# A change to a kernel

A Trainium2 kernel in Tile. Each change is traced through the code before it is run; then its result is given, and at the end why.

## The inputs

From the reference program:

~~~python
D_MODEL = 1024
BATCH = 1
SEQ = 256
DEPTH = 2
CHUNK = 64
D_MIX = D_MODEL
CONV_GROUPS = 8
CONV_GROUP_DIM = 64
W_CONV = CONV_GROUPS * CONV_GROUP_DIM
CONV_K = 3
LRU_HEADS = 8
LRU_HEAD_DIM = 64
W_LRU = LRU_HEADS * LRU_HEAD_DIM
LRU_CONV_K = 4
RG_C = 8.0
D_IN_TOT = 3 * W_CONV + 2 * W_LRU
D_FF = 3584
N_EXPERTS = 8
TOP_K = 2
N_DENSE = (DEPTH + 1) // 2
N_MOE = DEPTH // 2
EPS = 1e-6
kernel_name = "hybrid_shortconv_rglru_moe_trunk"
_drawn_inputs = setup_inputs
def setup_inputs(seed: int = 0) -> dict:
    key = jax.random.key(seed)
    ks = jax.random.split(key, 24)
    f32 = jnp.float32
    nrm = lambda k, shape, fan_in: jax.random.normal(k, shape, f32) * (fan_in ** -0.5)
    u = jax.random.uniform(ks[11], (DEPTH, W_LRU), f32, minval=0.9, maxval=0.999)
    a0 = u ** (1.0 / RG_C)
    lam = jnp.log(a0) - jnp.log1p(-a0)
    return {
        "x": jax.random.normal(ks[0], (BATCH, SEQ, D_MODEL), f32),
        "norm_mix": 1.0 + 0.02 * jax.random.normal(ks[1], (DEPTH, D_MODEL), f32),
        "norm_ffn": 1.0 + 0.02 * jax.random.normal(ks[2], (DEPTH, D_MODEL), f32),
        "norm_final": 1.0 + 0.02 * jax.random.normal(ks[3], (D_MODEL,), f32),
        "w_in": nrm(ks[4], (DEPTH, D_MODEL, D_IN_TOT), D_MODEL),
        "conv_w": nrm(ks[5], (DEPTH, CONV_K, W_CONV), CONV_K),
        "lru_conv_w": nrm(ks[6], (DEPTH, LRU_CONV_K, W_LRU), LRU_CONV_K),
        "lru_conv_b": 0.02 * jax.random.normal(ks[7], (DEPTH, W_LRU), f32),
        "lru_wa": nrm(ks[8], (DEPTH, LRU_HEADS, LRU_HEAD_DIM, LRU_HEAD_DIM), LRU_HEAD_DIM),
        "lru_ba": 0.02 * jax.random.normal(ks[9], (DEPTH, W_LRU), f32),
        "lru_wx": nrm(ks[10], (DEPTH, LRU_HEADS, LRU_HEAD_DIM, LRU_HEAD_DIM), LRU_HEAD_DIM),
        "lru_bx": 0.02 * jax.random.normal(ks[12], (DEPTH, W_LRU), f32),
        "lru_lambda": lam,
        "w_out": nrm(ks[13], (DEPTH, D_MIX, D_MODEL), D_MIX),
        "ffn_w_gate": nrm(ks[14], (N_DENSE, D_MODEL, D_FF), D_MODEL),
        "ffn_w_up": nrm(ks[15], (N_DENSE, D_MODEL, D_FF), D_MODEL),
        "ffn_w_down": nrm(ks[16], (N_DENSE, D_FF, D_MODEL), D_FF),
        "w_router": nrm(ks[17], (N_MOE, D_MODEL, N_EXPERTS), D_MODEL),
        "moe_w_gate": nrm(ks[18], (N_MOE, N_EXPERTS, D_MODEL, D_FF), D_MODEL),
        "moe_w_up": nrm(ks[19], (N_MOE, N_EXPERTS, D_MODEL, D_FF), D_MODEL),
        "moe_w_down": nrm(ks[20], (N_MOE, N_EXPERTS, D_FF, D_MODEL), D_FF),
    }
def setup_inputs(seed=0):
    import zlib
    import numpy as np
    out = dict(_drawn_inputs(seed))
    spreads = {}
    factors = {'norm_final': 8.996, 'lru_ba': 26.99, 'lru_bx': 8.0}
    for name, (base, spread) in spreads.items():
        noise = np.random.default_rng([zlib.crc32(name.encode()), seed]).standard_normal(out[name].shape)
        drawn = base * np.exp(spread * noise) if base else spread * noise
        out[name] = __import__('jax').numpy.asarray(drawn.astype(out[name].dtype))
    for name, factor in factors.items():
        out[name] = (out[name] * factor).astype(out[name].dtype)
    return out
~~~

## The kernel

This version passes the check below. Parts that the changes do not touch are left out, as marked.

~~~python
from contextlib import ExitStack
import concourse.bass as bass
import concourse.tile as tile
from concourse import mybir
from concourse._compat import with_exitstack
F32 = mybir.dt.float32
F16 = mybir.dt.float16
I32 = mybir.dt.int32
AF = mybir.ActivationFunctionType
OP = mybir.AluOpType
PSUM = bass.MemoryType.PSUM
P = 128
T = 256
D = 1024
KD = D // P
NE = 8
NG = 14
CAP = 80
EPS = 1e-6
SX = 16.0
SY = 4.0
SW = 256.0
IN_SCALE = 1.0 / (SX * SW)
OUT_SCALE = 1.0 / (SY * SW)
RAW = 11
SPLIT = 9
MOE = 28 + 3 * NG
SPARE = (("gw", "ig"), ("a", "th"), ("cs", "r"))
LEAD = (7.0, 3.0)
FIRST_SPARE = MOE + 9 + RAW
_SMALL = {}
_n = 0
for _name, _w in (("nm", 16), ("nf", 16), ("nl", 8), ("cw", 24), ("lw", 32), ("lb", 8), ("ba", 8),
                  ("bx", 8), ("lam", 8), ("wr", 64)):
    _SMALL[_name] = (_n, _n + _w)
    _n += _w
NSMALL = _n
NORMS = 40
@with_exitstack
def trunk(ctx: ExitStack, tc: tile.TileContext, x, w, small, gates, last, out):
    nc = tc.nc
    V, S, PE, G = nc.vector, nc.scalar, nc.tensor, nc.gpsimd
    const = ctx.enter_context(tc.tile_pool(name="const", bufs=1))
    rawp = ctx.enter_context(tc.tile_pool(name="rawp", bufs=RAW))
    spl = ctx.enter_context(tc.tile_pool(name="spl", bufs=SPLIT))
    wk = ctx.enter_context(tc.tile_pool(name="wk", bufs=1))
    pp = ctx.enter_context(tc.tile_pool(name="pp", bufs=4, space=PSUM))
    def t4(n, shape=(P, 4, T), dt=F32, **kw):
        return wk.tile(list(shape), dt, name=n, tag=n, **kw)
    def mm(shape=(P, 2, T), dt=F32):
        return pp.tile(list(shape), dt, name="mm", tag="mm", bufs=4)
    def acc(shape=(P, 2, T), dt=F32):
        return pp.tile(list(shape), dt, name="acc", tag="acc", bufs=4)
    xT = t4("xT", (P, KD, T))
    for k in range(0, KD, 2):
        nc.sync.dma_start(xT[:, k:k + 2], x[:, k:k + 2])
    sm = const.tile([P, NSMALL], F32, name="sm")
    nc.sync.dma_start(sm[:, :NORMS], small[:, :NORMS])
    par = {n: sm[:, a:b] for n, (a, b) in _SMALL.items()}
    raw, parts = {}, {}
    state = {"loaded": 0, "split": 0, "experts": False}
    NT = w.shape[0]
    def load(upto):
        while state["loaded"] < min(upto, NT, NT if state["experts"] else FIRST_SPARE):
            i = state["loaded"]
            at = i - FIRST_SPARE
            if 0 <= at < len(SPARE):
                raw[i] = [(slice(j * 1024, (j + 1) * 1024), t4(n, (P, 1024))) for j, n in enumerate(SPARE[at])]
            else:
                t = rawp.tile([P, 2048], F32, name="raw")
                raw[i] = [(sl, t[:, sl]) for sl in pieces(i)]
            for sl, t in raw[i]:
                nc.sync.dma_start(t, w[i][:, sl])
            state["loaded"] += 1
    def pieces(i):
        n = 2 if i in (0, NT - 2, NT - 1) else 1
        return [slice(j * 2048 // n, (j + 1) * 2048 // n) for j in range(n)]
    def split_pieces(r, t, step=2048):
        for sl, src in r:
            n = sl.stop - sl.start
            for k in range(0, n, step):
                to = slice(sl.start + k, sl.start + min(k + step, n))
                yield t[:, 0, to], t[:, 1, to], src[:, k:min(k + step, n)]
    def heads(r, t, step=2048):
        for hi, _, src in split_pieces(r, t, step):
            S.activation(hi, src, AF.Copy, scale=SW)
    def tails(r, t, step=2048):
        for hi, lo, src in split_pieces(r, t, step):
            V.scalar_tensor_tensor(lo, src, SW, hi, op0=OP.mult, op1=OP.subtract)
    def split_tile(i, r):
        t = spl.tile([P, 2, 2048], F16, name="hl")
        for piece in split_pieces(r, t):
            hi, lo, src = piece
            S.activation(hi, src, AF.Copy, scale=SW)
            V.scalar_tensor_tensor(lo, src, SW, hi, op0=OP.mult, op1=OP.subtract)
        parts[i] = [t[:, 0], t[:, 1]]
    def whole(i):
        return i >= MOE and (i - MOE) % 6 == 5
    def split(upto):
        while state["split"] < min(upto, NT):
            i = state["split"]
            load(i + 1)
            if whole(i):
                parts[i] = [t[:, k:k + D] for _, t in raw.pop(i) for k in range(0, t.shape[1], D)]
            else:
                split_tile(i, raw.pop(i))
            state["split"] += 1
            load(i + 1 + RAW)
    def gate_weights(l):
        t = t4("gw", (P, 2, 4, P))
        nc.sync.dma_start(t, gates[:, l])
        return t
    load(3)
    nc.sync.dma_start(sm[:, NORMS:], small[:, NORMS:])
    load(4)
    gw = {0: gate_weights(0)}
    load(RAW)
    jp = const.tile([P, P], I32, name="jp")
    G.iota(jp, pattern=[[1, P]], base=0, channel_multiplier=-1)
    identf = const.tile([P, P], F32, name="identf")
    V.tensor_scalar(identf, jp, 0.0, None, op0=OP.is_equal)
    onesf = const.tile([P, 1], F32, name="onesf")
    V.memset(onesf, 1.0)
    early = const.tile([P, 1], F32, name="early")
    S.activation(early, onesf, AF.Sqrt)
    nsp = const.tile([P, 8], F32, name="nsp")
    psp = const.tile([P, 8], F32, name="psp")
    lws = const.tile([P, 32], F32, name="lws")
    wrg = const.tile([P, KD, NE], F32, name="wrg")
    def constants():
        lam = par["lam"]
        lt = const.tile([P, 6, 8], F32, name="lt")
# ... lines 133 to 150 left out
    nrm = {}
    def squares(ssq, sqs):
        V.tensor_tensor(sqs[0], sqs[0], sqs[1], op=OP.add)
        V.tensor_tensor(sqs[0][:, 0:2], sqs[0][:, 0:2], sqs[0][:, 2:4], op=OP.add)
        V.tensor_tensor(ssq, sqs[0][:, 0], sqs[0][:, 1], op=OP.add)
    def rows(sqs):
        ms = acc((P, 2))
        for n, sq in enumerate(sqs):
            for c in range(2):
                PE.matmul(ms[:, c:c + 1], sq[:, c * P:(c + 1) * P], onesf, start=(n == 0 and c == 0),
                          stop=(n == len(sqs) - 1), skip_group_check=True)
        sd = wk.tile([P, 2], F32, name="sd", bufs=2)
        r = wk.tile([P, 2], F32, name="rn", bufs=2)
        V.tensor_scalar(sd, ms, 1.0 / (D * SX * SX), EPS / (SX * SX), op0=OP.mult, op1=OP.add)
        S.activation(sd, sd, AF.Sqrt)
        V.reciprocal(r, sd)
        return r, sd
    def spread(cols, o):
        for c in range(2):
            PE.transpose(o[:, c * P:(c + 1) * P], cols[:, c:c + 1].to_broadcast([P, P]), identf)
    def limited(sd):
        sdl = wk.tile([P, 2], F32, name="sdl", bufs=2)
        rl = wk.tile([P, 2], F32, name="rl", bufs=2)
        V.tensor_scalar(sdl, sd, 1.0 / (8.0 * SX), None, op0=OP.max)
        V.reciprocal(rl, sdl)
        o = mm((P, T))
        spread(rl, o)
        rs = wk.tile([P, T], F32, name="rs", bufs=2)
        S.activation(rs, o, AF.Copy)
        nrm["rs"], nrm["sdl"] = rs, sdl
    def chunk(h, k, gcol, scale):
        xs = wk.tile([P, T], F32, name="xs", bufs=2)
        V.scalar_tensor_tensor(xs, xT[:, k], gcol[:, k:k + 1], scale, op0=OP.mult, op1=OP.mult)
        S.activation(h[:, 0, k], xs, AF.Copy)
        V.tensor_tensor(h[:, 1, k], xs, h[:, 0, k], op=OP.subtract)
# ... lines 186 to 199 left out
    def residual(accs, gcol):
        sqs = [t4("uc"), t4("r")]
        h = t4("h", (P, 2, KD, T), F16)
        for d in range(KD):
            V.scalar_tensor_tensor(xT[:, d], accs[d // 2][:, d % 2], OUT_SCALE, xT[:, d], op0=OP.mult, op1=OP.add)
            chunk(h, d, gcol, nrm["rs"])
            S.activation(sqs[d // 4][:, d % 4], xT[:, d], AF.Square)
        got = {}
        def sums():
            ssq = wk.tile([P, T], F32, name="ssq")
            squares(ssq, sqs)
            r, sd = rows([ssq])
            q = wk.tile([P, 2], F32, name="q", bufs=2)
            V.scalar_tensor_tensor(q, r, IN_SCALE, nrm["sdl"], op0=OP.mult, op1=OP.mult)
            got["q"], got["sd"] = q, sd
        def finish():
            o = acc((P, T))
            spread(got["q"], o)
            nrm["rr"] = wk.tile([P, T], F32, name="rr", bufs=2)
            S.activation(nrm["rr"], o, AF.Copy)
            return got["sd"]
        return h, sums, finish
    def both(row):
        return row[:, None, :].to_broadcast([P, 2, T])
    def mm3(o, wt, cols, a_hi, a_lo, start, stop):
        PE.matmul(o, wt[0][:, cols], a_hi, start=start, stop=False, skip_group_check=True)
        PE.matmul(o, wt[0][:, cols], a_lo, start=False, stop=False, skip_group_check=True)
        PE.matmul(o, wt[1][:, cols], a_hi, start=False, stop=stop, skip_group_check=True)
    pos = {"t": 0}
    def take(n=1):
        i = pos["t"]
        pos["t"] += n
        return list(range(i, i + n))
    def proj(h, look):
        (i,) = take()
        split(i + 1)
        wt = parts.pop(i)
        o = mm()
        for k in range(KD):
            for c in range(2):
                mm3(o[:, c], wt, slice(k * 256 + c * P, k * 256 + (c + 1) * P), h[:, 0, k], h[:, 1, k],
                    start=(k == 0 and c == 0), stop=(k == KD - 1))
        split(i + 1 + look)
        return o
    def mixer(l, h, sums, finish, later):
# ... lines 245 to 254 left out
        uc = t4("uc")
# ... lines 256 to 269 left out
        ge = t4("ge")
# ... lines 271 to 278 left out
        if rr is not None:
            rr2 = wk.tile([P, T], F32, name="rr2")
            V.tensor_tensor(rr2, rr, rr, op=OP.mult)
        cs = t4("cs")
        def c_gate(s):
            o = proj(h, 2)
            sl = slice(2 * s, 2 * s + 2)
            if rr is not None:
                V.tensor_tensor(cs[:, sl], o, both(rr2), op=OP.mult)
            else:
                S.activation(cs[:, sl], o, AF.Copy, scale=IN_SCALE * IN_SCALE)
        c_gate(0)
        r, ig = t4("r"), t4("ig")
# ... lines 292 to 297 left out
        a, th = t4("a"), t4("th")
# ... lines 299 to 303 left out
        V.tensor_tensor(ig, ig, uc, op=OP.mult)
        V.scalar_tensor_tensor(th, a2, 1.0, th, op0=OP.add, op1=OP.mult)
# ... lines 306 to 308 left out
        V.tensor_tensor(th, th, ig, op=OP.mult)
        flat = lambda t: t.rearrange("p j t -> p (j t)")
        hs = t4("uc")
        V.tensor_tensor_scan(flat(hs), flat(a), flat(th), 0.0, op0=OP.mult, op1=OP.add)
        yb = wk.tile([P, 2, 4, T], F16, name="yb", tag="ge")
        yf = t4("r")
        V.scalar_tensor_tensor(yf, hs, SY, ge, op0=OP.mult, op1=OP.mult)
# ... lines 316 to 329 left out
        yc = wk.tile([P, 2, 4, T], F16, name="yc", tag="cs")
# ... lines 331 to 337 left out
        accs = [acc() for _ in range(4)]
        for n, kk in enumerate((4, 6, 0, 2)):
            (i,) = take()
            split(i + 1)
            wt = parts.pop(i)
            order = [(q, d) for q in range(2) for d in range(KD)]
            if n == 3:
                order = [(q, d) for d in range(KD) for q in range(2)]
            for q, d in order:
                y, k = (yb, kk + q - 4) if kk >= 4 else (yc, kk + q)
                mm3(accs[d // 2][:, d % 2], wt, slice(q * D + d * P, q * D + (d + 1) * P), y[:, 0, k], y[:, 1, k],
                    start=(n == 0 and q == 0 and d % 2 == 0), stop=(n == 3 and q == 1))
            split(i + 3)
        return accs
    def gate_up(ig, iu, h, n, between=None):
        if isinstance(iu, int) and iu < MOE:
            split(iu + 1)
        wts = [parts.pop(ig), parts.pop(iu)]
        if 4 * n <= 512:
            banks = [mm((P, 2, 2, n))]
            o = [[banks[0][:, a, c] for c in range(2)] for a in range(2)]
            first = {(0, 0)}
        else:
            banks = [mm((P, 2, n)) for _ in range(2)]
            o = [[banks[c][:, a] for c in range(2)] for a in range(2)]
            first = {(0, 0), (0, 1)}
        for a in range(2):
            for k in range(KD):
                for c in range(2):
                    mm3(o[a][c], wts[a], slice(k * 256 + c * P, k * 256 + (c + 1) * P), h(0, k), h(1, k),
                        start=(k == 0 and (a, c) in first), stop=(k == KD - 1))
            if a == 0 and between is not None:
                between()
        return banks
    def hidden(banks, n, hd, rr=None, tags=("ssq", "rr2")):
        for b, bank in enumerate(banks):
            if rr is not None:
                gu = wk.tile([P, 2, T], F32, name="gu", tag=("uc", "ge")[b])
                V.tensor_tensor(gu, bank, both(rr), op=OP.mult)
                bank, scale, sg, hf = gu, 1.0, gu[:, 0], gu[:, 1]
            else:
                shape = list(bank.shape[:1]) + list(bank.shape[2:])
                scale = IN_SCALE
                sg, hf = [wk.tile(shape, F32, name=f"sg{i}", tag=t) for i, t in enumerate(tags)]
            S.activation(sg, bank[:, 0], AF.Silu, scale=scale)
            if hd.dtype == F32:
                V.scalar_tensor_tensor(hd, bank[:, 1], scale * SY * SW, sg, op0=OP.mult, op1=OP.mult)
                continue
            V.scalar_tensor_tensor(hf, bank[:, 1], scale * SY, sg, op0=OP.mult, op1=OP.mult)
            sl = slice(0, 2) if len(banks) == 1 else b
            S.activation(hd[:, 0, sl], hf, AF.Copy)
            V.tensor_tensor(hd[:, 1, sl], hf, hd[:, 0, sl], op=OP.subtract)
        return hd
    def ffn(l, h, sums, finish, later):
        hh = lambda part, k: h[:, part, k]
        accs = []
        def down(g, i, hd):
            split(i + 1)
            wt = parts.pop(i)
            if g == 0:
                accs.extend(acc() for _ in range(4))
            order = [(c, d) for c in range(2) for d in range(KD)]
            if g == NG - 1:
                order = [(c, d) for d in range(KD) for c in range(2)]
            for c, d in order:
                mm3(accs[d // 2][:, d % 2], wt, slice(c * D + d * P, c * D + (d + 1) * P), hd[:, 0, c], hd[:, 1, c],
                    start=(g == 0 and c == 0 and d % 2 == 0), stop=(g == NG - 1 and c == 1))
        def space(g):
            return wk.tile([P, 2, 2, T], F16, name="hd", tag=("cs", "a", "th")[g % 3])
        waiting = []
        for g in range(NG):
            ig, iu, idn = take(3)
            banks = gate_up(ig, iu, hh, T, finish if g == 1 else None)
            split(idn + 1 + 3)
            if g == 0:
                sums()
                held = (banks, idn)
                continue
            if g == 1:
                waiting.append((0, held[1], hidden(held[0], T, space(0), nrm["rr"])))
                later()
            hd = hidden(banks, T, space(g), nrm["rr"])
            waiting.append((g, idn, hd))
            if 0 < g < NG - 1:
                down(*waiting.pop(0))
        while waiting:
            down(*waiting.pop(0))
        return accs
    def moe(l, accs, extra_load):
# ... lines 427 to 431 left out
        B = lambda n, *s, dt=F32: wk.tile([P, *s], dt, name=n)
        half = D // 2
        def yts(c, q):
            return xT[:, 4 * q + c:4 * q + c + 3:2]
        hg = wk.tile([P, 2, 2, D], F16, name="hg", tag="h")
        lg, slot, sel = B("lg", 2, NE), B("slot", 2, NE), B("sel", 2, NE, dt=F16)
        rS = B("rS", 2)
        def another(i, step):
            t = spl.tile([P, 2, 2048], F16, name="hl")
            parts[i] = [t[:, 0], t[:, 1]]
            return list(split_pieces(raw.pop(i), t, step))
        def head(piece):
            S.activation(piece[0], piece[2], AF.Copy, scale=SW)
        def tail(piece):
            V.scalar_tensor_tensor(piece[1], piece[2], SW, piece[0], op0=OP.mult, op1=OP.subtract)
        def routing():
# ... lines 448 to 451 left out
            ssq = wk.tile([P, T], F32, name="ssq")
            xg = [t4("uc"), t4("ge")]
            sqs = {}
            def residual_chunk(d):
                V.scalar_tensor_tensor(xT[:, d], accs[d // 2][:, d % 2], OUT_SCALE, xT[:, d], op0=OP.mult, op1=OP.add)
                for c in range(2):
                    PE.matmul(logit[:, c], xT[:, d, c * P:(c + 1) * P], wrg[:, d], start=(d == 0 and c == 0),
                              stop=(d == KD - 1), skip_group_check=True)
            def square(d):
                sqs[d] = ssq if d == 0 else wk.tile([P, T], F32, name="sq", tag=("xs", "rs", "rr")[d % 3], bufs=2)
                S.activation(sqs[d], xT[:, d], AF.Square)
            def add(d):
                V.tensor_tensor(ssq, ssq, sqs[d], op=OP.add)
            for p in range(4):
# ... lines 466 to 479 left out
            rk, sd = B("rk", 2, NE), wk.tile([P, 2], F32, name="sd", bufs=2)
# ... lines 481 to 498 left out
            def turn(q, c):
                tr = turned[q, c] = (acc if (q, c) == (1, 1) else mm)((P, half))
                for z in range(4):
                    PE.transpose(tr[:, z * P:(z + 1) * P], xg[q][:, z, c * P:(c + 1) * P], identf)
                S.activation(hg[:, c, 0, q * half:(q + 1) * half], tr, AF.Copy, scale=rS[:, c:c + 1])
            def rest(q, c):
                sl = slice(q * half, (q + 1) * half)
                V.scalar_tensor_tensor(hg[:, c, 1, sl], turned[q, c], rS[:, c:c + 1], hg[:, c, 0, sl], op0=OP.mult,
                                       op1=OP.subtract)
# ... lines 508 to 531 left out
        lists, got, hes = {}, {}, {}
        def gather_lists(e):
            lists[e] = wk.tile([P, 2, CAP], F16, name="oh", tag="rs", bufs=2)
            for c in range(2):
                V.tensor_scalar(lists[e][:, c], iota1, slot[:, c, e:e + 1], None, op0=OP.is_equal)
            hes[e] = wk.tile([P, KD, 2, CAP], F16, name="he", tag=("uc", "ge")[e % 2])
        def gather_products(e, q):
            o = got[e, q] = mm((P, 2, 2, CAP))
            for z in range(2):
                k = 2 * q + z
                for part in range(2):
                    for c in range(2):
                        PE.matmul(o[:, z, part], hg[:, c, part, k * P:(k + 1) * P], lists[e][:, c],
                                  start=(z == 0 and part == 0 and c == 0), stop=(c == 1), skip_group_check=True)
        def gather_parts(e, q):
            S.activation(hes[e][:, 2 * q:2 * q + 2], got.pop((e, q)), AF.Copy)
        comb = B("comb", 2, NE)
        def softmax():
            mx, ex, sv = B("mx", 2), B("ex", 2, NE), B("sv", 2)
            V.tensor_reduce(mx, lg, axis=mybir.AxisListType.X, op=OP.max)
            V.tensor_tensor(ex, lg, mx[:, :, None].to_broadcast([P, 2, NE]), op=OP.subtract)
            for c in range(2):
                V.tensor_scalar(ex[:, c], ex[:, c], rS[:, c:c + 1], 1.0 / SX, op0=OP.mult, op1=OP.mult)
            S.activation(ex, ex, AF.Exp)
            V.tensor_tensor(ex, ex, sel, op=OP.mult)
            V.tensor_reduce(sv, ex, axis=mybir.AxisListType.X, op=OP.add)
            V.reciprocal(sv, sv)
            V.tensor_scalar(sv, sv, 1.0 / SY, None, op0=OP.mult)
            V.tensor_tensor(comb, ex, sv[:, :, None].to_broadcast([P, 2, NE]), op=OP.mult)
        most, mx1, mxi, each = B("most", NE), B("mx1", 1), B("mxi", 1, dt=I32), B("each", NE, dt=I32)
        def lengths():
            total = mm((P, NE))
            for c in range(2):
                PE.matmul(total, onesq, sel[:, c], start=(c == 0), stop=(c == 1))
            V.tensor_copy(most, total)
            V.tensor_reduce(mx1, most, axis=mybir.AxisListType.X, op=OP.max)
            V.tensor_copy(mxi, mx1)
            V.tensor_copy(each, most)
        def turn_back(q):
            o = mm((P, 2, T))
            for c in range(2):
                for z in range(2):
                    PE.transpose(o[:, c, z * P:(z + 1) * P], xT[:, 2 * q + z, c * P:(c + 1) * P], identf)
            S.activation(xT[:, 2 * q:2 * q + 2], o, AF.Copy)
        sgt, back = {}, {}
        def scatter_turn(e):
            back[e] = mm((CAP, T))
            for c in range(2):
                PE.matmul(back[e][:, c * P:(c + 1) * P], lists[e][:, c], identh, start=(c == 0), stop=(c == 1),
                          skip_group_check=True)
        def scatter_copy(e):
            sgt[e] = wk.tile([CAP, T], F16, name="sgt", tag="rr", bufs=2)
            S.activation(sgt[e], back.pop(e), AF.Copy)
        steps = [(e, g) for e in range(NE) for g in range(NG)]
        eaccs = {}
        def down(e, g, i, hd):
            wt = parts.pop(i)
            if g == 0:
                eaccs[e] = [acc((CAP, half)) for _ in range(2)]
            if whole(i):
                for c in range(2):
                    for q in range(2):
                        PE.matmul(eaccs[e][q], hd[:, c], wt[c][:, q * half:(q + 1) * half], start=(g == 0 and c == 0),
                                  stop=(g == NG - 1 and c == 1), skip_group_check=True)
                return
            for c in range(2):
                for part, wpart in ((0, 0), (0, 1), (1, 0)):
                    for q in range(2):
                        PE.matmul(eaccs[e][q], hd[:, part, c], wt[wpart][:, c * D + q * half:c * D + (q + 1) * half],
                                  start=(g == 0 and c == 0 and part == 0 and wpart == 0),
                                  stop=(g == NG - 1 and c == 1 and part == 1), skip_group_check=True)
        def evacuate(e):
            ye = wk.tile([CAP, 2, D], F16, name="ye", tag="r")
            for q in range(2):
                sl = slice(q * half, (q + 1) * half)
                S.activation(ye[:, 0, sl], eaccs[e][q], AF.Copy, scale=OUT_SCALE * SY)
                V.scalar_tensor_tensor(ye[:, 1, sl], eaccs[e][q], OUT_SCALE * SY, ye[:, 0, sl], op0=OP.mult,
                                       op1=OP.subtract)
            return ye
        def combine(e, ye, c=None):
            for c in range(2) if c is None else (c,):
                for q in range(2):
                    o = mm((P, half))
                    for part in range(2):
                        PE.matmul(o, sgt[e][:, c * P:(c + 1) * P], ye[:, part, q * half:(q + 1) * half],
                                  start=(part == 0), stop=(part == 1))
                    V.scalar_tensor_tensor(yts(c, q), o.rearrange("p (n t) -> p n t", n=2), comb[:, c, e:e + 1],
                                           yts(c, q), op0=OP.mult, op1=OP.add)
        todo = {"heads": MOE + 10, "tails": MOE + 10, "n": 9}
        halves = {}
        def next_heads():
            while todo["heads"] < NT and whole(todo["heads"]):
                i = todo["heads"]
                parts[i] = [t[:, k:k + D] for _, t in raw.pop(i) for k in range(0, t.shape[1], D)]
                todo["heads"] += 1
            i = todo["heads"]
            if i == NT:
                return
            todo["heads"] += 1
            t = spl.tile([P, 2, 2048], F16, name="hl")
            halves[i] = (raw.pop(i), t)
            heads(*halves[i])
            parts[i] = [t[:, 0], t[:, 1]]
        def next_tails():
            while todo["tails"] < NT and whole(todo["tails"]):
                todo["tails"] += 1
            i = todo["tails"]
            if i == NT:
                return
            todo["tails"] += 1
            todo["n"] += 1
            tails(*halves.pop(i))
            load(i + 1 + RAW + len(SPARE))
        def groups():
            ready = None
            for n, (e, g) in enumerate(steps):
                ig, iu, idn = take(3)
                he = hes[e]
                bank = gate_up(ig, iu, lambda part, k: he[:, k, part], CAP)[0]
                if ready is not None and n > 1:
                    combine(*ready, c=(g - 1))
                    if g == 2:
                        ready = None
                if g == 4:
                    scatter_turn(e)
                if n == 1:
                    lengths()
                if e == 0 and 5 <= g < 9:
                    turn_back(g - 5)
                if 8 <= g < 12 and e + 1 < NE:
                    gather_products(e + 1, g - 8)
                if n:
                    down(*before)
                used = 2 * (n + 1) + (n + 1) // 2
                lead = LEAD[0] + (LEAD[1] - LEAD[0]) * n / (len(steps) - 1)
                k = max(1 if n == 0 else 0, used + int(lead) - todo["n"])
                sg, hf = [wk.tile([P, 2, CAP], F32, name=f"sg{j}", tag=t) for j, t in enumerate(("ssq", "rr2"))]
                hd = wk.tile([P, 2, CAP] if whole(idn) else [P, 2, 2, CAP], F32 if whole(idn) else F16, name="hdm",
                             tag="xs", bufs=2)
                for j in range(k + 2):
                    if j < k:
                        next_heads()
                    if j == 0:
                        S.activation(sg, bank[:, 0], AF.Silu, scale=IN_SCALE)
                    if j < k:
                        next_tails()
                    if j == 0:
                        V.scalar_tensor_tensor(hd if whole(idn) else hf, bank[:, 1],
                                               IN_SCALE * SY * (SW if whole(idn) else 1.0), sg, op0=OP.mult,
                                               op1=OP.mult)
                    if j == 1 and not whole(idn):
                        S.activation(hd[:, 0], hf, AF.Copy)
                        V.tensor_tensor(hd[:, 1], hf, hd[:, 0], op=OP.subtract)
                if n and before[1] == NG - 1:
                    ready = (before[0], evacuate(before[0]))
                if g == 4:
                    scatter_copy(e)
                if n == 3:
                    softmax()
                if g == 7 and e + 1 < NE:
                    gather_lists(e + 1)
                if 8 <= g < 12 and e + 1 < NE:
                    gather_parts(e + 1, g - 8)
                if n == 4:
                    counts["longest"] = nc.values_load(mxi[0:1, 0:1], min_val=0, max_val=T)
                if e == NE - 1 and g == 0:
                    extra_load()
                before = (e, g, idn, hd)
            return before
        counts = {}
        with tc.manual_schedule(engines={mybir.EngineType.PE, mybir.EngineType.DVE, mybir.EngineType.Activation}):
            routing()
            before = groups()
        longest = counts["longest"]
        with tc.If(longest > CAP):
            over = B("over", 2, NE)
            V.tensor_scalar(over, slot, float(CAP), OUT_SCALE * SY, op0=OP.is_gt, op1=OP.mult)
            V.tensor_tensor(over, over, comb, op=OP.mult)
            h = spl.tile([P, 2, KD, T], F16, name="hall", tag="hl")
            for c in range(2):
                for k in range(KD):
                    o = mm((P, 2, P))
                    for part in range(2):
                        PE.matmul(o[:, part], hg[:, c, part, k * P:(k + 1) * P], identh, start=(part == 0),
                                  stop=(part == 1), skip_group_check=True)
                    S.activation(h[:, :, k, c * P:(c + 1) * P], o, AF.Copy)
            hh = lambda part, k: h[:, part, k]
            for e in range(NE):
                count = nc.values_load(each[0:1, e:e + 1], min_val=0, max_val=T)
                with tc.If(count > CAP):
                    with tc.For_i(0, NG, 1) as g:
                        for n in range(3):
                            r = rawp.tile([P, 2048], F32, name="raw")
                            at = g * 3 + (base + e * NG * 3 + n)
                            nc.sync.dma_start(r, w[bass.ds(at, 1)].rearrange("o p c -> (o p) c"))
                            split_tile(("spill", n), [(slice(0, 2048), r)])
                        banks = gate_up(("spill", 0), ("spill", 1), hh, T)
                        hd = hidden(banks, T, wk.tile([P, 2, 2, T], F16, name="hds", tag="gw"), tags=("uc", "ge"))
                        wt = parts.pop(("spill", 2))
                        for c in range(2):
                            for q in range(2):
                                o = mm((P, half))
                                for z in range(2):
                                    for n, (part, wpart) in enumerate(((0, 0), (0, 1), (1, 0))):
                                        PE.matmul(o, hd[:, part, z, c * P:(c + 1) * P],
                                                  wt[wpart][:, z * D + q * half:z * D + (q + 1) * half],
                                                  start=(z == 0 and n == 0), stop=(z == 1 and n == 2))
                                V.scalar_tensor_tensor(yts(c, q), o.rearrange("p (n t) -> p n t", n=2),
                                                       over[:, c, e:e + 1], yts(c, q), op0=OP.mult, op1=OP.add)
        ready = B("ready", 1)
        S.activation(ready, xT[:, 0, 0:1], AF.Square)
        S.activation(ready, ready, AF.Sqrt)
        down(*before)
        combine(NE - 1, evacuate(NE - 1))
        return yts
    def routing_constants():
        V.tensor_scalar(upto, jp, 0.0, None, op0=OP.is_ge)
        V.memset(onesq, 1.0)
        V.tensor_scalar(identh, jp, 0.0, None, op0=OP.is_equal)
        G.iota(earlier, pattern=[[1, NE], [-1, NE]], base=0, channel_multiplier=0, allow_small_or_imprecise_dtypes=True)
        V.tensor_scalar(earlier, earlier, 0.0, None, op0=OP.is_gt)
        G.iota(iota1, pattern=[[1, CAP]], base=1, channel_multiplier=0, allow_small_or_imprecise_dtypes=True)
    upto = const.tile([P, P], F16, name="upto")
    onesq = const.tile([P, P], F16, name="onesq")
    identh = const.tile([P, P], F16, name="identh")
    earlier = const.tile([P, NE, NE], F32, name="earlier")
    iota1 = const.tile([P, CAP], F32, name="iota1")
    late = {}
    def gl_load():
        late["gl"] = t4("cs", (P, D))
        nc.sync.dma_start(late["gl"], last.partition_broadcast(P))
    nm, nf = par["nm"], par["nf"]
    h, sd = first_norm(nm[:, 0:8])
    V.tensor_scalar(lws, par["lw"], IN_SCALE, None, op0=OP.mult)
    def later0(sd):
        constants()
        limited(sd)
    accs = mixer(0, h, None, lambda: sd, later0)
    h, sums, finish = residual(accs, nf[:, 0:8])
    def later1():
        routing_constants()
        limited(nrm["sd1"])
    def finish1():
        nrm["sd1"] = finish()
    gw[1] = gate_weights(1)
    accs = ffn(0, h, sums, finish1, later1)
    h, sums, finish = residual(accs, nm[:, 8:16])
    accs = mixer(1, h, sums, finish, lambda sd: None)
    yts = moe(1, accs, gl_load)
    gl = late["gl"]
    half = D // 2
    fs = wk.tile([P, 2, 2], F32, name="fs")
    fr = wk.tile([P, 2], F32, name="fr")
    for c in range(2):
        for q in range(2):
            junk = t4(("a", "th")[q], (P, half))
            S.activation(junk.rearrange("p (n t) -> p n t", n=2), yts(c, q), AF.Square, accum_out=fs[:, c, q:q + 1])
        V.tensor_tensor(fr[:, c:c + 1], fs[:, c, 0:1], fs[:, c, 1:2], op=OP.add)
        V.tensor_scalar(fr[:, c:c + 1], fr[:, c:c + 1], 1.0 / D, EPS, op0=OP.mult, op1=OP.add)
        S.activation(fr[:, c:c + 1], fr[:, c:c + 1], AF.Sqrt)
        V.reciprocal(fr[:, c:c + 1], fr[:, c:c + 1])
        ot = t4(("uc", "ge")[c], (P, D))
        for q in range(2):
            sl = slice(q * half, (q + 1) * half)
            V.tensor_tensor(ot[:, sl].rearrange("p (n t) -> p n t", n=2), yts(c, q),
                            gl[:, sl].rearrange("p (n t) -> p n t", n=2), op=OP.mult)
        for q in range(2):
            sl = slice(q * half, (q + 1) * half)
            if q == 0:
                S.activation(ot[:, sl], ot[:, sl], AF.Copy, scale=fr[:, c:c + 1])
            else:
                V.tensor_scalar(ot[:, sl], ot[:, sl], fr[:, c:c + 1], None, op0=OP.mult)
            nc.sync.dma_start(out[c * P:(c + 1) * P, sl], ot[:, sl])
def _stream(np, inputs):
    f = lambda n: np.ascontiguousarray(inputs[n], dtype=None)
    w_in, w_out = f("w_in"), f("w_out")
    tiles = []
    def mix(l):
        a = w_in[l].reshape(KD, P, 5, 2, 256)[:, :, [3, 4, 0, 2, 1]]
        tiles.append(a.transpose(2, 3, 1, 0, 4).reshape(10, P, 2048))
        b = w_out[l].reshape(4, 2, P, D)[[2, 3, 0, 1]]
        tiles.append(b.transpose(0, 2, 1, 3).reshape(4, P, 2048))
    def swiglu(wg, wu, wd):
        n = wg.shape[0]
        a = [m.reshape(n, KD, P, NG, 256).transpose(0, 3, 2, 1, 4).reshape(n, NG, 1, P, 2048) for m in (wg, wu)]
        a.append(wd.reshape(n, NG, 2, P, D).transpose(0, 1, 3, 2, 4).reshape(n, NG, 1, P, 2048))
        tiles.append(np.concatenate(a, axis=2).reshape(n * NG * 3, P, 2048))
    mix(0)
    swiglu(f("ffn_w_gate"), f("ffn_w_up"), f("ffn_w_down"))
    mix(1)
    swiglu(f("moe_w_gate")[0], f("moe_w_up")[0], f("moe_w_down")[0])
    return np.concatenate(tiles, axis=0)
def _layout(np, inputs):
    a = lambda n: np.asarray(inputs[n])
    cols = lambda m: m.reshape(-1, P).T
    conv = lambda m: m.reshape(2, -1, 4, P).transpose(3, 0, 2, 1).reshape(P, -1)
    small = np.concatenate([
        cols(a("norm_mix")), cols(a("norm_ffn")), cols(a("norm_final")), conv(a("conv_w")), conv(a("lru_conv_w")),
        cols(a("lru_conv_b")), cols(a("lru_ba")), cols(a("lru_bx")), cols(a("lru_lambda")),
        a("w_router")[0].reshape(KD, P, NE).transpose(1, 0, 2).reshape(P, -1),
    ], axis=1)
    gates = np.zeros((P, 2, 2, 4, P), a("lru_wa").dtype)
    for n, name in enumerate(("lru_wa", "lru_wx")):
        m = a(name).reshape(2, 4, 2, 64, 64)
        for s in range(2):
            gates[s * 64:(s + 1) * 64, :, n, :, s * 64:(s + 1) * 64] = m[:, :, s].transpose(2, 0, 1, 3)
    x = a("x")[0].reshape(T, KD, P).transpose(2, 1, 0)
    return {"x": x, "w": _stream(np, inputs), "small": small, "gates": gates, "last": a("norm_final")}
def kernel(**inputs):
    import numpy as np
    import concourse.bacc as bacc
    from concourse.bass_utils import run_bass_kernel_spmd
    nc = bacc.Bacc("TRN2", target_bir_lowering=False, num_devices=1, dynamic_dma_scratch_size=1024)
    arrays, args = {}, []
    for name, v in _layout(np, inputs).items():
        v = np.ascontiguousarray(v)
        arrays[f"in_{name}"] = v
        args.append(nc.dram_tensor(f"in_{name}", v.shape, mybir.dt.from_np(v.dtype), kind="ExternalInput").ap())
    args.append(nc.dram_tensor("out_0", (T, D), F32, kind="ExternalOutput").ap())
# ... lines 851 to 855 left out
~~~

## The check

Each version is built for the chip and then run in the instruction-level simulator with its race detector on. The run must end, and the outputs must be finite and agree with the reference within bounds. A version can fail by a data race, a semaphore race, a deadlock, NaN or inf, wrong values, a read of memory that it has not written, or a refusal by the build. The simulator fills memory that was never written with NaN and refuses most reads of bytes that still belong to an earlier tile. Tile gives a tile its slot at its first write; tiles of one tag take their slots in the order in which the code first writes them, while other ready work may be reordered; a deadlock over slots is found when the kernel is built.

## Change 1, to the kernel above

~~~diff
--- before.py
+++ after.py
@@ -27,6 +27,8 @@
 MOE = 28 + 3 * NG
 SPARE = (("gw", "ig"), ("a", "th"), ("cs", "r"))
 LEAD = (7.0, 3.0)
+CLOSE = ((12, 2.0), (4, 1.0))
+REST = 12
 FIRST_SPARE = MOE + 9 + RAW
 _SMALL = {}
 _n = 0
@@ -73,7 +75,7 @@
                 nc.sync.dma_start(t, w[i][:, sl])
             state["loaded"] += 1
     def pieces(i):
-        n = 2 if i in (0, NT - 2, NT - 1) else 1
+        n = 2 if i in (0, NT - 3, NT - 2, NT - 1) else 1
         return [slice(j * 2048 // n, (j + 1) * 2048 // n) for j in range(n)]
     def split_pieces(r, t, step=2048):
         for sl, src in r:
@@ -87,8 +89,8 @@
     def tails(r, t, step=2048):
         for hi, lo, src in split_pieces(r, t, step):
             V.scalar_tensor_tensor(lo, src, SW, hi, op0=OP.mult, op1=OP.subtract)
-    def split_tile(i, r):
-        t = spl.tile([P, 2, 2048], F16, name="hl")
+    def split_tile(i, r, t=None):
+        t = spl.tile([P, 2, 2048], F16, name="hl") if t is None else t
         for piece in split_pieces(r, t):
             hi, lo, src = piece
             S.activation(hi, src, AF.Copy, scale=SW)
@@ -361,13 +363,15 @@
             banks = [mm((P, 2, n)) for _ in range(2)]
             o = [[banks[c][:, a] for c in range(2)] for a in range(2)]
             first = {(0, 0), (0, 1)}
-        for a in range(2):
+        sided = not (isinstance(iu, int) and iu < MOE)
+        for t in range(2):
             for k in range(KD):
-                for c in range(2):
-                    mm3(o[a][c], wts[a], slice(k * 256 + c * P, k * 256 + (c + 1) * P), h(0, k), h(1, k),
+                for n in range(2):
+                    a, c = (n, t) if sided else (t, n)
+                    mm3(o[a][c], wts[t], slice(k * 256 + n * P, k * 256 + (n + 1) * P), h(0, k), h(1, k),
                         start=(k == 0 and (a, c) in first), stop=(k == KD - 1))
-            if a == 0 and between is not None:
-                between()
+            if t == 0 and between is not None:
+                between(*banks)
         return banks
     def hidden(banks, n, hd, rr=None, tags=("ssq", "rr2")):
         for b, bank in enumerate(banks):
@@ -608,15 +612,16 @@
                 V.scalar_tensor_tensor(ye[:, 1, sl], eaccs[e][q], OUT_SCALE * SY, ye[:, 0, sl], op0=OP.mult,
                                        op1=OP.subtract)
             return ye
-        def combine(e, ye, c=None):
-            for c in range(2) if c is None else (c,):
-                for q in range(2):
-                    o = mm((P, half))
-                    for part in range(2):
-                        PE.matmul(o, sgt[e][:, c * P:(c + 1) * P], ye[:, part, q * half:(q + 1) * half],
-                                  start=(part == 0), stop=(part == 1))
-                    V.scalar_tensor_tensor(yts(c, q), o.rearrange("p (n t) -> p n t", n=2), comb[:, c, e:e + 1],
-                                           yts(c, q), op0=OP.mult, op1=OP.add)
+        def add_up(e, ye, c, q):
+            o = mm((P, half))
+            for part in range(2):
+                PE.matmul(o, sgt[e][:, c * P:(c + 1) * P], ye[:, part, q * half:(q + 1) * half],
+                          start=(part == 0), stop=(part == 1))
+            V.scalar_tensor_tensor(yts(c, q), o.rearrange("p (n t) -> p n t", n=2), comb[:, c, e:e + 1],
+                                   yts(c, q), op0=OP.mult, op1=OP.add)
+        def combine(e, ye, c):
+            for q in range(2):
+                add_up(e, ye, c, q)
         todo = {"heads": MOE + 10, "tails": MOE + 10, "n": 9}
         halves = {}
         def next_heads():
@@ -642,9 +647,10 @@
             todo["n"] += 1
             tails(*halves.pop(i))
             load(i + 1 + RAW + len(SPARE))
-        def groups():
-            ready = None
-            for n, (e, g) in enumerate(steps):
+        later = {"ready": None}
+        def groups(begin, end):
+            ready, before = later["ready"], later.get("before")
+            for n, (e, g) in list(enumerate(steps))[begin:end]:
                 ig, iu, idn = take(3)
                 he = hes[e]
                 bank = gate_up(ig, iu, lambda part, k: he[:, k, part], CAP)[0]
@@ -664,6 +670,7 @@
                     down(*before)
                 used = 2 * (n + 1) + (n + 1) // 2
                 lead = LEAD[0] + (LEAD[1] - LEAD[0]) * n / (len(steps) - 1)
+                lead = min([lead] + [x for at, x in CLOSE if n >= len(steps) - at])
                 k = max(1 if n == 0 else 0, used + int(lead) - todo["n"])
                 sg, hf = [wk.tile([P, 2, CAP], F32, name=f"sg{j}", tag=t) for j, t in enumerate(("ssq", "rr2"))]
                 hd = wk.tile([P, 2, CAP] if whole(idn) else [P, 2, 2, CAP], F32 if whole(idn) else F16, name="hdm",
@@ -682,6 +689,9 @@
                     if j == 1 and not whole(idn):
                         S.activation(hd[:, 0], hf, AF.Copy)
                         V.tensor_tensor(hd[:, 1], hf, hd[:, 0], op=OP.subtract)
+                for j in range(used + (1 if n == len(steps) - 2 else 3) - todo["n"]):
+                    next_heads()
+                    next_tails()
                 if n and before[1] == NG - 1:
                     ready = (before[0], evacuate(before[0]))
                 if g == 4:
@@ -697,11 +707,85 @@
                 if e == NE - 1 and g == 0:
                     extra_load()
                 before = (e, g, idn, hd)
-            return before
+            later["ready"], later["before"] = ready, before
+        def last_group():
+            e, g = steps[-1]
+            ig, iu, idn = take(3)
+            he = hes[e]
+            pieces = {}
+            for i in (ig, iu):
+                t = spl.tile([P, 2, 2048], F16, name="hl")
+                pieces[i] = list(split_pieces(raw.pop(i), t))
+                parts[i] = [t[:, 0], t[:, 1]]
+            parts[idn] = [t[:, k:k + D] for _, t in raw.pop(idn) for k in range(0, t.shape[1], D)]
+            hd = wk.tile([P, 2, CAP], F32, name="hdl", tag="xs", bufs=2)
+            sg = wk.tile([P, 2, CAP], F32, name="sg0", tag="ssq")
+            def unit(bank, c):
+                S.activation(sg[:, c], bank[:, 0, c], AF.Silu, scale=IN_SCALE)
+                V.scalar_tensor_tensor(hd[:, c], bank[:, 1, c], IN_SCALE * SY * SW, sg[:, c], op0=OP.mult, op1=OP.mult)
+            def between(bank):
+                down(*later["before"])
+                for n, piece in enumerate(pieces[iu]):
+                    head(piece)
+                    tail(piece)
+                unit(bank, 0)
+            for piece in pieces[ig]:
+                head(piece)
+                tail(piece)
+            bank = gate_up(ig, iu, lambda part, k: he[:, k, part], CAP, between)[0]
+            unit(bank, 1)
+            ready = B("ready", 1)
+            S.activation(ready, onesf, AF.Sqrt)
+            wt = parts.pop(idn)
+            for c in range(2):
+                for q in range(2):
+                    PE.matmul(eaccs[e][q], hd[:, c], wt[c][:, q * half:(q + 1) * half], start=False, stop=(c == 1),
+                              skip_group_check=True)
+            ye = evacuate(e)
+            gl = late["gl"]
+            fs, pre = B("fs", 2, 2), B("pre", 2)
+            fr = B("fr", 2)
+            two = lambda t: t.rearrange("p (n t) -> p n t", n=2)
+            ots = [t4(("uc", "ge")[c], (P, D)) for c in range(2)]
+            def square(c, q):
+                junk = t4(("a", "th")[q], (P, half))
+                S.activation(two(junk), yts(c, q), AF.Square, accum_out=fs[:, c, q:q + 1])
+            def rms(c):
+                V.scalar_tensor_tensor(fr[:, c:c + 1], fs[:, c, 1:2], 1.0 / D, pre[:, c:c + 1], op0=OP.mult, op1=OP.add)
+                S.activation(fr[:, c:c + 1], fr[:, c:c + 1], AF.Sqrt)
+            def put(c):
+                for q in range(2):
+                    sl = slice(q * half, (q + 1) * half)
+                    if q == 0:
+                        S.activation(ots[c][:, sl], ots[c][:, sl], AF.Copy, scale=fr[:, c:c + 1])
+                    else:
+                        V.tensor_scalar(ots[c][:, sl], ots[c][:, sl], fr[:, c:c + 1], None, op0=OP.mult)
+                    nc.sync.dma_start(out[c * P:(c + 1) * P, sl], ots[c][:, sl])
+            def scaled(c, q):
+                sl = slice(q * half, (q + 1) * half)
+                V.tensor_tensor(two(ots[c][:, sl]), yts(c, q), two(gl[:, sl]), op=OP.mult)
+            for c in range(2):
+                for q in range(2):
+                    add_up(e, ye, c, q)
+                    square(c, q)
+                    if q == 0:
+                        if c == 1:
+                            rms(0)
+                        V.tensor_scalar(pre[:, c:c + 1], fs[:, c, 0:1], 1.0 / D, EPS, op0=OP.mult, op1=OP.add)
+            scaled(0, 0)
+            V.reciprocal(fr[:, 0:1], fr[:, 0:1])
+            scaled(0, 1)
+            put(0)
+            rms(1)
+            scaled(1, 0)
+            V.reciprocal(fr[:, 1:2], fr[:, 1:2])
+            scaled(1, 1)
+            put(1)
         counts = {}
-        with tc.manual_schedule(engines={mybir.EngineType.PE, mybir.EngineType.DVE, mybir.EngineType.Activation}):
+        ordered = {mybir.EngineType.PE, mybir.EngineType.DVE, mybir.EngineType.Activation}
+        with tc.manual_schedule(engines=ordered):
             routing()
-            before = groups()
+            groups(0, len(steps) - REST)
         longest = counts["longest"]
         with tc.If(longest > CAP):
             over = B("over", 2, NE)
@@ -716,17 +800,19 @@
                                   stop=(part == 1), skip_group_check=True)
                     S.activation(h[:, :, k, c * P:(c + 1) * P], o, AF.Copy)
             hh = lambda part, k: h[:, part, k]
+            spill = [spl.tile([P, 2, 2048], F16, name="spill", tag="hl") for _ in range(3)]
             for e in range(NE):
                 count = nc.values_load(each[0:1, e:e + 1], min_val=0, max_val=T)
                 with tc.If(count > CAP):
                     with tc.For_i(0, NG, 1) as g:
                         for n in range(3):
-                            r = rawp.tile([P, 2048], F32, name="raw")
                             at = g * 3 + (base + e * NG * 3 + n)
-                            nc.sync.dma_start(r, w[bass.ds(at, 1)].rearrange("o p c -> (o p) c"))
-                            split_tile(("spill", n), [(slice(0, 2048), r)])
+                            r = [(slice(j * 1024, (j + 1) * 1024), t4(t, (P, 1024))) for j, t in enumerate(SPARE[0])]
+                            for sl, t in r:
+                                G.dma_start(t, w[bass.ds(at, 1)].rearrange("o p c -> (o p) c")[:, sl])
+                            split_tile(("spill", n), r, spill[n])
                         banks = gate_up(("spill", 0), ("spill", 1), hh, T)
-                        hd = hidden(banks, T, wk.tile([P, 2, 2, T], F16, name="hds", tag="gw"), tags=("uc", "ge"))
+                        hd = hidden(banks, T, wk.tile([P, 2, 2, T], F16, name="hds", tag="r"), tags=("a", "th"))
                         wt = parts.pop(("spill", 2))
                         for c in range(2):
                             for q in range(2):
@@ -738,12 +824,9 @@
                                                   start=(z == 0 and n == 0), stop=(z == 1 and n == 2))
                                 V.scalar_tensor_tensor(yts(c, q), o.rearrange("p (n t) -> p n t", n=2),
                                                        over[:, c, e:e + 1], yts(c, q), op0=OP.mult, op1=OP.add)
-        ready = B("ready", 1)
-        S.activation(ready, xT[:, 0, 0:1], AF.Square)
-        S.activation(ready, ready, AF.Sqrt)
-        down(*before)
-        combine(NE - 1, evacuate(NE - 1))
-        return yts
+        with tc.manual_schedule(engines=ordered):
+            groups(len(steps) - REST, len(steps) - 1)
+            last_group()
     def routing_constants():
         V.tensor_scalar(upto, jp, 0.0, None, op0=OP.is_ge)
         V.memset(onesq, 1.0)
@@ -774,34 +857,10 @@
     def finish1():
         nrm["sd1"] = finish()
     gw[1] = gate_weights(1)
-    accs = ffn(0, h, sums, finish1, later1)
+    accs = ffn(0, h, sums, lambda *_: finish1(), later1)
     h, sums, finish = residual(accs, nm[:, 8:16])
     accs = mixer(1, h, sums, finish, lambda sd: None)
-    yts = moe(1, accs, gl_load)
-    gl = late["gl"]
-    half = D // 2
-    fs = wk.tile([P, 2, 2], F32, name="fs")
-    fr = wk.tile([P, 2], F32, name="fr")
-    for c in range(2):
-        for q in range(2):
-            junk = t4(("a", "th")[q], (P, half))
-            S.activation(junk.rearrange("p (n t) -> p n t", n=2), yts(c, q), AF.Square, accum_out=fs[:, c, q:q + 1])
-        V.tensor_tensor(fr[:, c:c + 1], fs[:, c, 0:1], fs[:, c, 1:2], op=OP.add)
-        V.tensor_scalar(fr[:, c:c + 1], fr[:, c:c + 1], 1.0 / D, EPS, op0=OP.mult, op1=OP.add)
-        S.activation(fr[:, c:c + 1], fr[:, c:c + 1], AF.Sqrt)
-        V.reciprocal(fr[:, c:c + 1], fr[:, c:c + 1])
-        ot = t4(("uc", "ge")[c], (P, D))
-        for q in range(2):
-            sl = slice(q * half, (q + 1) * half)
-            V.tensor_tensor(ot[:, sl].rearrange("p (n t) -> p n t", n=2), yts(c, q),
-                            gl[:, sl].rearrange("p (n t) -> p n t", n=2), op=OP.mult)
-        for q in range(2):
-            sl = slice(q * half, (q + 1) * half)
-            if q == 0:
-                S.activation(ot[:, sl], ot[:, sl], AF.Copy, scale=fr[:, c:c + 1])
-            else:
-                V.tensor_scalar(ot[:, sl], ot[:, sl], fr[:, c:c + 1], None, op0=OP.mult)
-            nc.sync.dma_start(out[c * P:(c + 1) * P, sl], ot[:, sl])
+    moe(1, accs, gl_load)
 def _stream(np, inputs):
     f = lambda n: np.ascontiguousarray(inputs[n], dtype=None)
     w_in, w_out = f("w_in"), f("w_out")
@@ -811,15 +870,19 @@
         tiles.append(a.transpose(2, 3, 1, 0, 4).reshape(10, P, 2048))
         b = w_out[l].reshape(4, 2, P, D)[[2, 3, 0, 1]]
         tiles.append(b.transpose(0, 2, 1, 3).reshape(4, P, 2048))
-    def swiglu(wg, wu, wd):
+    def swiglu(wg, wu, wd, sided=False):
         n = wg.shape[0]
-        a = [m.reshape(n, KD, P, NG, 256).transpose(0, 3, 2, 1, 4).reshape(n, NG, 1, P, 2048) for m in (wg, wu)]
+        if sided:
+            a = [np.stack([wg, wu]).reshape(2, n, KD, P, NG, 2, P).transpose(1, 4, 5, 3, 2, 0, 6)
+                 .reshape(n, NG, 2, P, 2048)]
+        else:
+            a = [m.reshape(n, KD, P, NG, 256).transpose(0, 3, 2, 1, 4).reshape(n, NG, 1, P, 2048) for m in (wg, wu)]
         a.append(wd.reshape(n, NG, 2, P, D).transpose(0, 1, 3, 2, 4).reshape(n, NG, 1, P, 2048))
         tiles.append(np.concatenate(a, axis=2).reshape(n * NG * 3, P, 2048))
     mix(0)
     swiglu(f("ffn_w_gate"), f("ffn_w_up"), f("ffn_w_down"))
     mix(1)
-    swiglu(f("moe_w_gate")[0], f("moe_w_up")[0], f("moe_w_down")[0])
+    swiglu(f("moe_w_gate")[0], f("moe_w_up")[0], f("moe_w_down")[0], sided=True)
     return np.concatenate(tiles, axis=0)
 def _layout(np, inputs):
     a = lambda n: np.asarray(inputs[n])
~~~

### Trace

1. Hunks in order, no judgement.
- `CLOSE`, `REST = 12`: constants for the tail of the expert steps.
- `pieces`: tile NT-3 is loaded in two halves, still one `raw` slot.
- `split_tile(i, r, t=None)`: a caller may supply its `hl` tile.
- `gate_up`: loop order, weight columns, and `between(*banks)`; touches `mm` banks.
- `combine` becomes `add_up` plus `combine(e, ye, c)`; `mm` banks, `xT`, `comb`.
- `groups(begin, end)`: `later["ready"]` and `later["before"]` carry state; `lead` is capped; an extra heads/tails loop is added (`raw`, `hl`).
- `last_group`: `hl` tiles, `hdl` (tag `xs`), `sg0` (tag `ssq`), `ready`, outputs in `uc`/`ge`, junk in `a`/`th`, `fs`, `pre`, `fr`.
- Spill branch: three long-lived `hl` tiles, raw data in `gw`/`ig`, `hds` in tag `r`, silu scratch in `a`/`th`, loads on the GPSIMD queue.
- The branch now stands between `groups(0, 100)` and `groups(100, 111)`.
- Old epilogue removed; `finish1` wrapped; `_stream` gets a sided layout.

2. Sided layout. `np.stack([wg, wu])` reshaped to (2, n, KD, P, NG, 2, P) and transposed (1,4,5,3,2,0,6) gives (n, NG, half, P, KD, gate/up, P). Column = k*256 + gu*128 + p, tile index = half. `gate_up` with `a, c = (n, t)` reads `wts[t]` at `k*256 + n*P`: half t, matrix n. It matches. The loop reuses the name `n`, but `banks`, `o` and `first` are formed earlier, so the shadowing is harmless. Dense calls have integer `iu < MOE` and keep (a, c) = (t, n).

3. Written bits in `gate_up`. With CAP = 80, 4*80 = 320 fits the one-bank case; the only start is (0,0) at k=0, t=0, the first matmul. The others find cleared bits and overwrite, which agrees with the Trainium skill's PSUM page on first_mm. For T = 256 in the spill branch, `first` is {(0,0),(0,1)}: t=0, n=0 starts bank 0, and t=1, n=0 starts bank 1. Each is the first write of its bank.

4. Does `unit(bank, 0)` read a bank that the PE is writing? It is issued after t=0 and before t=1, and the t=1 matmuls write that same bank. Tile tracks same-bank pairs of two engines, so these matmuls wait on the Silu and the VectorE read. No start follows, so the t=0 sums stay. Closed. The VectorE op reads one PSUM tensor (`bank[:, 1, c]`) and SBUF `sg`, which is legal.

5. Counts. NT = 28 + 42 + 336 = 406, and there are 112 steps. Tiles 403, 404, 405 belong to n = 111; (405-70) % 6 = 5, so 405 is whole. Split tiles through 402 are 333 - 55 = 278. At n=109, used = 220 + 55 = 275 and the new loop goes to 278. At n=110, used = 222 + 55 = 277; `lead` 1 gives 278, the loop bound 277 + 1 = 278. So 403 and 404 stay in `raw` for `last_group`. Middle: n=99 has used = 250 and `int(lead)` = int(3.43) = 3, target 253. At n=100 used = 252; two more are taken to reach 255. An even step needs used+3 for its down tile and the next pair; the new loop gives it. Closed.

6. Loads. `load(i + 1 + RAW + 3)` reaches 406 well before n=110, so `raw.pop(403..405)` finds entries. After n=99 the raw ring is full of prefetched expert tiles, consumed only after the branch. A `raw` allocation inside the branch could not be met, and the branch indeed uses `SPARE[0]`, the tags `gw` and `ig`. Their last stream tile is 90, split early, so both are free.

7. `hl` slots at the branch: 253 - 250 = 3 split tiles are outstanding, plus `hall` and three `spill`: 7 of 9. Enough.

8. Which tags are live across the branch? `hes[7]` is in `ge` (7 % 2 = 1), read by every remaining `gate_up`; the branch left `uc`/`ge` for `a`/`th`. `late["gl"]` is in `cs`, loaded at e=7, g=0, and the branch does not use `cs`. `before`'s `hd` is in `xs`, `sgt` in `rr`, `lists` in `rs`; none is taken in the branch. `over` has its own tag. Remaining: tag `r`, used by `hds` and by `ye` in `evacuate`.

9. Is an old `ye` still needed when the branch begins? n = 98 is e=7, g=0 with `before` = (6, 13, ...), so `ready = (before[0], evacuate(before[0]))` writes `ye` of expert 6 into tag `r`. n = 99 is e=7, g=1: `combine(*ready, c=(g - 1))` does c=0 only. `if g == 2: ready = None` does not fire. `groups(0, 100)` ends here, with `later["ready"]` holding (6, ye). n = 100, g=2, is the first step of the second call, and there `combine(..., c=1)` reads `ye` again.

10. Slot of `hds`. `wk` has bufs=1, and `wk.tile([P, 2, 2, T], F16, name="hds", tag="r")` is first written inside the `If`/`For_i`, at `S.activation(hd[:, 0, sl], hf, AF.Copy)` in `hidden`. It needs the one `r` slot. That slot is released after every accessor of `ye`, including the c=1 matmuls of n=100. Those are emitted after the `If`.

11. Can scheduling rescue this? An `If` is one discrete unit, so outside instructions cannot be interleaved into it. The matmuls of n=100 come later on the PE under `manual_schedule(engines=ordered)`, behind the `gate_up` of n=100. Nor could they move ahead of the branch by data: VectorE's accumulation into `yts(c, q)` follows the branch's writes of the same `xT` columns. So `hds` waits for `ye`, and `ye`'s release waits for code after the branch. The branch is built whether or not any expert exceeds 80, so the cycle does not depend on the inputs. In the version before, the last use of `ye` for expert 6 preceded the `If`, expert 7's `ye` came after it, and `hds` used `gw`.

12. Remaining places. `last_group` opens with hd in `xs` (two bufs) while `before`'s is live: fits. `hes[7]` in `ge` is finished before `ots[1]` is first written, and `uc` is free. `pre`, `fs` and `fr` are written before they are read: c=0's `fs[:, 0, 1]` is set by `square(0, 1)` before `rms(0)`. Here `a`/`th` junk comes after the last scratch use. Evacuating expert 7 takes tag `r` after expert 6's last combine.

13. Weighing. Layout, PSUM starts, tile counts and raw slots all close. One fault stands: a tag `r` cycle between `ye` of expert 6, carried over the branch, and `hds` inside it. It holds on every schedule and is met when slots are assigned, before any value is computed. The forecast is a deadlock over slots found at build.

Verdict before the run: it deadlocks (chance of passing: 10 in 100).

### Result

The version deadlocked.

~~~text
DeadlockException: Deadlock detected!
Tile hds_17951 (needed by I-17730, BassTileConditionalBlock from kernel.py::790) is waiting for a slot of tag 'r' of pool 'wk' (bufs=1); all of that tag's slots are held by ye_17581.
Tile raw_17714 (needed by I-17715, InstDMACopy from kernel.py::75) is waiting for a slot of tag 'raw' (without tag= or offset=, a tile's tag is its name) of pool 'rawp' (bufs=11); all of that tag's slots are held by raw_17062, raw_17206, raw_17211, raw_17322, raw_17328, raw_17448, raw_17450, raw_17456, raw_17461, raw_17571, raw_17577.
If the tiles on a line above must be live at the same time, raise bufs= for their tag or give some of them another tag.
  line 914, in kernel: with tile.TileContext(nc) as tc:
~~~

## Trying a fix

Steps 9 to 11 found it: `hds_17951` is the branch's tile, `ye_17581` expert 6's, with one `r` slot. `raw_17714` waits behind eleven prefetched tiles until the branch passes. The branch needs a free tag: `uc` is idle between `hes[6]`, last read at n=97, and `ots[0]`.

~~~diff
--- before.py
+++ after.py
@@ -813,5 +813,5 @@
                             split_tile(("spill", n), r, spill[n])
                         banks = gate_up(("spill", 0), ("spill", 1), hh, T)
-                        hd = hidden(banks, T, wk.tile([P, 2, 2, T], F16, name="hds", tag="r"), tags=("a", "th"))
+                        hd = hidden(banks, T, wk.tile([P, 2, 2, T], F16, name="hds", tag="uc"), tags=("a", "th"))
                         wt = parts.pop(("spill", 2))
                         for c in range(2):
~~~

`hds` takes 2048 bytes per partition in `uc`, whose slot already holds 4096, so space does not grow. The slot is released by reads before the branch, and `ye` keeps `r` undisturbed. `raw_17714` should get a slot once later steps consume theirs. What remains is a fault that the build had not reached, in the second call of `groups` or in `last_group`; the printed counts show none. Chance of passing: 85 in 100.

The patched version passed the check.

The run confirms that `uc` is free for `hds` and that the wait on `raw` was no separate fault. The patched version was not run on a chip. The patch cures the fault for the check by removing the shared slot, adds no wait on later code and gives up no part of the change. Whether the run took the spill branch, and so computed with `hds` in `uc`, is not shown.

## Why change 1 failed

A conditional block is placed whole, so every slot that it needs and that a tile from outside it still holds must come free through accessors that run before it. Here the branch's tiles come first in the order of first writes in tag `mm`, and the matmuls that read `ye` after the `tc.If` write an `mm` tile of their own, so they cannot run before it and free the slot. That rule follows from Tile's slot assignment and the code; the build's message shows this case of it.

In the kernel before change 1 `hds` used `gw`, expert 6 was combined before the `If`, and expert 7's `ye` came after it.

On a chip. The build stops while the instructions are being ordered, so no program exists and nothing reaches a chip.

The trace in hindsight. The forecast was right. Steps 9 and 10 decided it, with the same tag, holder and waiter as the message. Step 6's full `raw` ring is borne out by the eleven held slots. Step 11 is false in one clause: "Nor could they move ahead of the branch by data". The c=1 matmuls read `sgt` and `ye`, which the branch does not write, and write an `mm` tile of their own; only VectorE's accumulation into `yts(c, q)` depends on the branch's data. What holds the matmuls is the manual order behind the `gate_up` of n=100, which the same step also names, and the order of first writes in tag `mm`, in which the branch's tiles come first. The counts in steps 5 and 7 recompute. The passing run of the patched version settles the doubts closed in steps 2 to 7 and 12 for the simulator's inputs, save those on the values that the spill branch computes.

To carry over. When a change moves a `tc.If` into the middle of an ordered loop, list each tile written before it and read after it, including values carried in dictionaries, and compare their tags with every tag first written inside the branch.
